# A change to a kernel

A Trainium2 kernel in raw Bass. Each change is traced through the code before it is run; then its result is given, and at the end why.

## The inputs

From the reference program:

~~~python
D_MODEL = 1024
BATCH = 1
SEQ = 512
DEPTH = 1
ATT_GROUPS = ((128, 1), (512, 4), (2048, 16))
N_ATT_GROUPS = 3
ATT_HEADS_PER_GROUP = 4
ATT_HEAD_DIM = 128
N_ATT_HEADS = N_ATT_GROUPS * ATT_HEADS_PER_GROUP
ATT_GROUP_WIDTH = ATT_HEADS_PER_GROUP * ATT_HEAD_DIM
ATT_BLOCK = 128
ML_HEADS = 8
ML_QK_DIM = 64
ML_V_DIM = 128
ML_QK_WIDTH = ML_HEADS * ML_QK_DIM
ML_V_WIDTH = ML_HEADS * ML_V_DIM
ML_CHUNK = 64
CONV_WIDTH = 4
D_FF = 4 * D_MODEL
N_BUCKETS = 32
MAX_DISTANCE = 2048
N_BRANCHES = 2
EPS = 1e-6
IN_SPLITS = (
    N_ATT_GROUPS * ATT_GROUP_WIDTH,
    N_ATT_GROUPS * ATT_GROUP_WIDTH,
    N_ATT_GROUPS * ATT_GROUP_WIDTH,
    ML_QK_WIDTH,
    ML_QK_WIDTH,
    ML_V_WIDTH,
    ML_V_WIDTH,
    ML_HEADS,
    ML_HEADS,
    N_BRANCHES * D_MODEL,
)
D_IN = sum(IN_SPLITS)
kernel_name = 'hybrid_dilated_attn_mlstm_block'
_drawn_inputs = setup_inputs
def setup_inputs(seed: int = 0) -> dict:
    key = jax.random.key(seed)
    ks = jax.random.split(key, 20)
    f32 = jnp.float32
    def w(k, shape, fan_in, gain=1.0):
        return jax.random.normal(k, shape, f32) * (gain * fan_in ** -0.5)
    def gain_vec(k, shape):
        return 1.0 + 0.02 * jax.random.normal(k, shape, f32)
    gate_bias_offset = jnp.stack([jnp.zeros((ML_HEADS,), f32),
                                  jnp.linspace(3.0, 6.0, ML_HEADS, dtype=f32)])
    return {
        'x': jax.random.normal(ks[0], (BATCH, SEQ, D_MODEL), f32),
        'c': jax.random.normal(ks[1], (BATCH, D_MODEL), f32),
        'w_ada': w(ks[2], (DEPTH, D_MODEL, 6 * D_MODEL), D_MODEL, 0.5),
        'b_ada': 0.02 * jax.random.normal(ks[3], (DEPTH, 6 * D_MODEL), f32),
        'norm1_g': gain_vec(ks[4], (DEPTH, D_MODEL)),
        'norm2_g': gain_vec(ks[5], (DEPTH, D_MODEL)),
        'w_in': w(ks[6], (DEPTH, D_MODEL, D_IN), D_MODEL),
        'b_if': gate_bias_offset + 0.1 * jax.random.normal(ks[7], (DEPTH, 2, ML_HEADS), f32),
        'conv_w': w(ks[8], (DEPTH, CONV_WIDTH, 2 * ML_QK_WIDTH), CONV_WIDTH),
        'conv_b': 0.02 * jax.random.normal(ks[9], (DEPTH, 2 * ML_QK_WIDTH), f32),
        'q_norm_g': gain_vec(ks[10], (DEPTH, ATT_HEAD_DIM)),
        'k_norm_g': gain_vec(ks[11], (DEPTH, ATT_HEAD_DIM)),
        'rel_bias': 0.5 * jax.random.normal(ks[12], (N_BUCKETS, N_ATT_HEADS), f32),
        'mlstm_norm_g': gain_vec(ks[13], (DEPTH, ML_V_WIDTH)),
        'w_att_out': w(ks[14], (DEPTH, ATT_GROUP_WIDTH, D_MODEL), ATT_GROUP_WIDTH),
        'w_ml_out': w(ks[15], (DEPTH, ML_V_WIDTH, D_MODEL), ML_V_WIDTH),
        'w_out': w(ks[16], (DEPTH, D_MODEL, D_MODEL), D_MODEL),
        'w_ff1': w(ks[17], (DEPTH, D_MODEL, D_FF), D_MODEL),
        'w_ff2': w(ks[18], (DEPTH, D_FF, D_MODEL), D_FF),
    }
def setup_inputs(seed=0):
    import zlib
    import numpy as np
    out = dict(_drawn_inputs(seed))
    spreads = {}
    factors = {'norm1_g': 8.0,
     'norm2_g': 6.129,
     'conv_b': 64.0,
     'q_norm_g': 8.0,
     'k_norm_g': 8.0,
     'rel_bias': 4.803,
     'mlstm_norm_g': 38.786}
    for name, (base, spread) in spreads.items():
        noise = np.random.default_rng([zlib.crc32(name.encode()), seed]).standard_normal(out[name].shape)
        drawn = base * np.exp(spread * noise) if base else spread * noise
        out[name] = __import__('jax').numpy.asarray(drawn.astype(out[name].dtype))
    for name, factor in factors.items():
        out[name] = (out[name] * factor).astype(out[name].dtype)
    return out
~~~

## The kernel

This version passes the check below. Parts that the changes do not touch are left out, as marked.

~~~python
from contextlib import ExitStack
import math
import numpy as np
import concourse.bass as bass
from concourse import mybir
ALU = mybir.AluOpType
ACT = mybir.ActivationFunctionType
AX = mybir.AxisListType
F32 = mybir.dt.float32
F32R = mybir.dt.float32r
P = 128
KB = 1024
SEQ = 512
D = 1024
DC = D // P
TT = SEQ // P
NBUCK = 32
MAXDIST = 2048
GROUPS = ((128, 1), (512, 4), (2048, 16))
NG = 3
AH = 4
DH = 128
MLH = 8
DK = 64
DV = 128
TAPS = 4
EPS = 1e-6
NEG = -1e30
C_AQ, C_AK, C_AV = 0, NG * AH * DH, 2 * NG * AH * DH
C_MQ = 3 * NG * AH * DH
C_MV = C_MQ + 2 * MLH * DK
C_MO = C_MV + MLH * DV
C_MI = C_MO + MLH * DV
C_MF = C_MI + MLH
C_GA = C_MF + MLH
C_GB = C_GA + D
TW = (3 * P - 1, 2 * P - 1, 2 * P - 1)
TO = (0, TW[0], TW[0] + TW[1])
TSUM = sum(TW)
U_CONV = 0
U_MO = 8
U_MV = 16
U_ATT = 24
U_YML = 60
U_YATT = 76
U_OUT = 92
U_FF = 100
RING = 4
NQ = 4
QU = 2 * DC
QT = QU // RING
WARM = 5
WARM2 = 2
def bucket_of(dist):
    exact = NBUCK // 2
    d = np.maximum(dist, exact).astype(np.float32)
    large = exact + (np.log(d / np.float32(exact)) / np.float32(math.log(MAXDIST / exact))
                     * np.float32(NBUCK - exact)).astype(np.int32)
    return np.where(dist < exact, dist, np.minimum(large, NBUCK - 1))
def bucket_one_hot():
    m = np.zeros((NBUCK + 1, TSUM), np.float32)
    for g, (window, dil) in enumerate(GROUPS):
        for x in range(TW[g]):
            delta = (2 * P - 1 if g == 0 else P - 1) - x
            if 0 <= delta <= window // dil:
                m[int(bucket_of(np.array(delta * dil))), TO[g] + x] = 1.0
            else:
                m[NBUCK, TO[g] + x] = NEG
    return m
def block_kernel(nc, x, c, w_ada, b_ada, norm1_g, norm2_g, w_in, b_if, conv_w, conv_b, q_norm_g, k_norm_g,
# ... lines 71 to 73 left out
    def at(name, kb, shape, dt=F32):
        off = base + int(kb * KB)
        assert off + 4 * int(np.prod(shape[1:])) <= limit, name
        return nc.alloc_sbuf_tensor_at(name, shape, dt, offset=off)
    xT = at("xT", 0, [P, DC, SEQ])
    wraw = at("wraw", 16, [P, RING, DC, P])
    whi = at("whi", 32, [P, RING, DC, P], F32R)
    wlo = at("wlo", 48, [P, RING, DC, P], F32R)
    uhi = at("uhi", 64, [P, DC, SEQ], F32R)
    ulo = at("ulo", 80, [P, DC, SEQ], F32R)
# ... lines 84 to 113 left out
    EW = (0, 512, 896, 1152, 1280)
# ... lines 115 to 160 left out
    CO = 204.25
# ... lines 162 to 183 left out
    N_VEC = 114
    ps = nc.alloc_psum_tensor("ps", [P, 8, 512], F32)
    f_dram = nc.dram_tensor("toeplitz_rows", (NG * AH, TSUM), F32)
    with ExitStack() as ctx:
        def sem(name):
            return ctx.enter_context(nc.semaphore(name))
# ... lines 190 to 202 left out
        w_lo_ready = sem("w_lo_ready")
        unit_done = sem("unit_done")
# ... lines 205 to 286 left out
        u2_lo = sem("u2_lo")
# ... lines 288 to 305 left out
            def cols_of(w, c0, kc=DC):
                return w[0:kc * P, c0:c0 + P].rearrange("(k p) n -> p k n", p=P), kc
# ... lines 308 to 324 left out
        def kchunks(u):
            return AH if U_YATT <= u < U_OUT and (u - U_YATT) % 2 else DC
        def taken(eng, u, turn=0):
            eng.wait_ge(bank_read[u % 2], u // 2 + 1 + RING // 2 * turn)
        diagonal = bass.AP(tensor=expd[:].tensor, offset=expd[:].offset, ap=[expd[:].ap[0], [SEQ + P, TT], [1, P]])
        block = ctx.enter_context(nc.Block())
        @block.sync
        def _(sp):
            sp.dma_start(crow[0:DC, :], c.rearrange("b (a p) -> (b a) p", p=P)).then_inc(c_in, 16)
            sp.dma_start(xtok[:], x[0].rearrange("(t p) d -> p t d", p=P)).then_inc(x_in, 16)
            def ada(i):
                if i >= 3:
                    sp.wait_ge(ada_accumulated, i - 2)
                g, k = divmod(i, 8)
                dst = adabuf if i < 16 else adabuf3
                sp.dma_start(dst[:, i % 3, :], w_ada[0, k * P:(k + 1) * P, 2 * D * g:2 * D * (g + 1)]).then_inc(
                    ada_in[i % 3], 16)
            def weights(u):
                if u >= RING:
                    sp.wait_ge(w_lo_ready, u - RING + 1)
                src, kc = slab(u)
                sp.dma_start(wraw[:, u % RING, 0:kc, :], src).then_inc(w_in_sem[u % RING], 16)
# ... lines 347 to 354 left out
            for u in range(RING):
                weights(u)
            for u in range(RING, U_FF):
                weights(u)
                if RING + 6 <= u < RING + 14:
                    ada(8 + u - RING - 6)
                if u == RING + 4:
# ... lines 362 to 365 left out
                    for g, (w, c0) in enumerate(((2 * P, 0), (P, 2 * P), (P, 3 * P))):
                        src = bass.AP(tensor=f_dram.ap().tensor, offset=g * AH * TSUM + TO[g],
                                      ap=[[1, P], [TSUM, AH], [1, w]])
                        sp.dma_start(stage[:, :, c0:c0 + w], src).then_inc(stage_in, 16)
                if U_YATT + 8 <= u < U_YATT + 16:
                    sp.wait_ge(unit_done, U_YATT)
                    ada(16 + u - U_YATT - 8)
            with sp.Fori(0, NQ) as q:
                for j in range(QU):
                    u = U_FF + j
                    sp.wait_ge(w_lo_ready, u - RING + 1 + QU * q)
                    if j < DC:
                        src = w_ff1[0][:, bass.ds(q * D + j * P, P)]
# ... lines 379 to 389 left out
        def _(pool):
# ... lines 391 to 399 left out
            pool.wait_ge(if_hi, 1)
            nc.gpsimd.tensor_tensor(iflo[:], ifraw[:], ifhi[:].bitcast(F32), ALU.subtract).then_inc(if_lo, 1)
            def low(u, turn=0):
                pool.wait_ge(w_hi_ready, u + 1 + RING * turn)
                kc, s = kchunks(u), u % RING
                nc.gpsimd.tensor_tensor(wlo[:, s, 0:kc, :], wraw[:, s, 0:kc, :], whi[:, s, 0:kc, :].bitcast(F32),
                                        ALU.subtract).then_inc(w_lo_ready, 1)
            pool.wait_ge(x_rstd, 1)
            for d in range(DC):
                nc.gpsimd.tensor_tensor(xn[:, d, :], xT[:, d, :], n1rs[:], ALU.mult).then_inc(xn_ready, 1)
                if d == 5:
                    low(0)
            def mask(h):
                pool.wait_ge(decay_diagonal, h + 1)
                nc.gpsimd.affine_select(out=diagonal, in_=diagonal, compare_op=ALU.is_ge, fill=0.0, base=0,
                                        pattern=[[0, TT], [1, P]], channel_multiplier=-1).then_inc(decay_masked, 1)
            def m_stack(h):
                own, other = (slice(DK * b, DK * b + DK) for b in (h % 2, 1 - h % 2))
                pool.wait_ge(stack_hi, h + 1)
                pool.wait_ge(w_lo_ready, U_MV + 4 + h)
                if h >= 1:
                    pool.wait_ge(decay_masked, h)
                k, q = mqk[own, 4 + h // 2, :], mqk[own, h // 2, :]
                khi, qhi = kst[h % 2][own, :].bitcast(F32), qst[h % 2][own, :].bitcast(F32)
                for n, (dst, src, hi) in enumerate(((kst[h % 2][other, :], k, khi), (qst[h % 2][other, :], q, qhi),
                                                    (qsw[h % 2][own, :], q, qhi))):
                    nc.gpsimd.tensor_tensor(dst, src, hi, ALU.subtract).then_inc(stack_lo, 1)
                    pool.wait_ge(stack_lo, 3 * h + n + 1)
            for u in range(1, U_ATT + RING):
                low(u)
                if u == U_MV + 3:
                    m_stack(0)
                if U_MV + 4 <= u:
                    mask(u - U_MV - 4)
                    if u < U_MV + 3 + MLH:
                        m_stack(u - U_MV - 3)
            for u0, u1 in ((U_ATT + RING, U_YATT), (U_YATT, U_OUT), (U_OUT, U_FF + RING)):
                with pool.Fori(0, (u1 - u0) // RING) as turn:
                    for i in range(RING):
                        low(u0 + i, turn)
            pool.wait_ge(x1_rstd, 1)
            for d in range(1, DC, 2):
                pool.wait_ge(x1_scaled, d + 1)
                nc.gpsimd.tensor_tensor(xa[:, d, :], xa[:, d, :], rs2[:], ALU.mult).then_inc(u2_odd, 1)
            for j in range(RING, QU):
                low(U_FF + j)
            with pool.Fori(1, NQ) as q:
                for j in range(QU):
                    low(U_FF + j, QT * q)
        @block.scalar
        def _(act):
            count = [0]
            def link(ins):
                count[0] += 1
                ins.then_inc(act_step, 1)
                act.wait_ge(act_step, count[0])
            def high(u, turn=0):
                act.wait_ge(w_in_sem[u % RING], 16 * (u // RING + 1) + 16 * turn)
                if u >= RING:
                    act.wait_ge(unit_done, u - RING + 1 + RING * turn)
                kc, s = kchunks(u), u % RING
                nc.scalar.copy(whi[:, s, 0:kc, :], wraw[:, s, 0:kc, :]).then_inc(w_hi_ready, 1)
            G = lambda u: ps[:, u % 2, :]
            def rows_of(a, r0, n):
                act.dma_start(vrows[r0:r0 + n, :], a).then_inc(vec_in, 16)
            rows_of(b_ada.rearrange("b (a p) -> (b a) p", p=P), K_BADA, 48)
            rows_of(norm1_g.rearrange("b (a p) -> (b a) p", p=P), K_N1, DC)
            rows_of(norm2_g.rearrange("b (a p) -> (b a) p", p=P), K_N2, DC)
            rows_of(conv_w[0].rearrange("t (a p) -> (t a) p", p=P), K_CW, TAPS * DC)
            rows_of(conv_b.rearrange("b (a p) -> (b a) p", p=P), K_CB, DC)
            rows_of(q_norm_g, K_QG, 1)
            rows_of(k_norm_g, K_KG, 1)
            rows_of(mlstm_norm_g.rearrange("b (a p) -> (b a) p", p=P), K_MG, DC)
            act.dma_start(onehot[:], one_hot).then_inc(oh_in, 16)
            act.wait_ge(if_zeroed, 1)
            act.dma_start(relb[0:NBUCK, :], rel_bias).then_inc(oh_in, 16)
            act.dma_start(bif[0:MLH, :], b_if[0, 0:1, :].rearrange("a h -> h a")).then_inc(bif_in, 16)
            act.dma_start(bif[32:32 + MLH, :], b_if[0, 1:2, :].rearrange("a h -> h a")).then_inc(bif_in, 16)
            nc.scalar.preload_act_table_set("natural_log_exp_and_others")
            act.wait_ge(c_transposed, 1)
            nc.scalar.activation(scE, ps[:, 7, 0:DC], ACT.Exp, scale=-1.0).then_inc(silu_exp, 1)
# ... lines 481 to 497 left out
            for u in range(RING - 1):
                high(u)
            act.wait_ge(ada_columns, 1)
            for d in range(DC):
                act.wait_ge(xn_ready, d + 1)
                nc.scalar.activation(uhi[:, d, :], xn[:, d, :], ACT.Identity, scale=a1[:, d:d + 1],
                                     bias=sh1[:, d:d + 1]).then_inc(u_hi, 1)
                if d == 1:
                    high(RING - 1)
            def after(u, turn=0, refill=True):
                act.wait_ge(unit_done, u + 1 + RING * turn)
                if refill:
                    high(u + RING, turn)
            def conv_sigmoid(u):
                act.wait_ge(conv_sum, u + 1)
                if u >= 1:
                    act.wait_ge(mqk_ready, u)
                nc.scalar.activation(csig[:], cacc[:, u % 2, :], ACT.Sigmoid).then_inc(conv_sigmoid_sem, 1)
            for u in range(U_CONV, U_MO):
                after(u)
                if u >= 2:
                    act.wait_ge(conv_sum, u - 1)
# ... lines 520 to 529 left out
            def m_stack(h):
                own, other = (slice(DK * b, DK * b + DK) for b in (h % 2, 1 - h % 2))
                act.wait_ge(mqk_ready, 5 + h // 2)
                if h >= 2:
                    act.wait_ge(mlstm_scores_done, 4 * (h - 1))
                nc.scalar.copy(kst[h % 2][own, :], mqk[own, 4 + h // 2, :])
                nc.scalar.copy(qst[h % 2][own, :], mqk[own, h // 2, :])
                nc.scalar.copy(qsw[h % 2][other, :], mqk[own, h // 2, :]).then_inc(stack_hi, 1)
# ... lines 538 to 547 left out
            def m_exp(h):
                if h >= 1:
                    act.wait_ge(mlstm_weights_ready, 4 * h)
                act.wait_ge(decay_clamped, h + 1)
                nc.scalar.activation(diagonal, dcl[:], ACT.Exp).then_inc(decay_diagonal, 1)
                for j in range(TT - 1):
                    last = nc.scalar.activation(expd[:, j, (j + 1) * P:], ps[:, 5, (j + 1) * P:SEQ], ACT.Exp,
                                                bias=eT[:, 0, j, h:h + 1])
                last.then_inc(decay_exp, 1)
            def m_high(h):
                act.wait_ge(h_gated, h + 1)
                nc.scalar.copy(hhi[:, h, :], hg[:]).then_inc(h_hi, 1)
            def m_norm(h):
                act.wait_ge(nq_copied, h + 1)
                for i in range(TT):
                    last = nc.scalar.activation(hn[:, i, :], ps[:, 6 + i // 2, (i % 2) * 256:(i % 2) * 256 + DV],
                                                ACT.Square, accum_out=ss[:, i:i + 1])
                last.then_inc(num_squares, 1)
                act.wait_ge(num_var, h + 1)
                link(nc.scalar.activation(nv, nv, ACT.Ln, scale=1.0 / DV, bias=small[:, 109:110]))
                nc.scalar.activation(nv, nv, ACT.Exp, scale=-0.5).then_inc(num_rstd, 1)
# ... lines 569 to 581 left out
            def exps(j):
                g = j % NG
                h = j // NG
                act.wait_ge(row_max_ready, j + 1)
                for t in range(TT):
                    lo = P if g == 0 and t == 0 else 0
                    w = 2 * P if g == 0 else P
                    last = nc.scalar.activation(prob[:, t, lo:w], sbias[:, t, lo:w], ACT.Exp,
                                                bias=stats[:, 0, g, t, h:h + 1], accum_out=stats[:, 1, g, t, h:h + 1])
                last.then_inc(probs_ready, 1)
            def o_copy(j):
                g, h = j % NG, j // NG
                dil = GROUPS[g][1]
                act.wait_ge(pv_done, j + 1)
                nc.scalar.copy(outT[:, j, :].rearrange("p (s r) -> p s r", r=dil),
                               ps[:, 7, :].rearrange("p (r s) -> p s r", r=dil)).then_inc(o_copied, 1)
            def rstd(n):
                act.wait_ge(qk_sumsq, n + 1)
                if n >= 2:
                    act.wait_ge(qk_normed, n - 1)
                link(nc.scalar.activation(rsb[:, n % 2, :], ps[:, 6, :], ACT.Ln, scale=1.0 / DH,
                                           bias=small[:, 109:110]))
                nc.scalar.activation(rsb[:, n % 2, :], rsb[:, n % 2, :], ACT.Exp, scale=-0.5).then_inc(qk_rstd, 1)
            for s in range(36):
                u = U_ATT + s
                j, part = divmod(s, 3)
                after(u)
                if part < 2:
                    n = 2 * j + part
# ... lines 611 to 629 left out
            for t in range(16):
                u = U_YML + t
                n, part = divmod(t, 2)
                if t == 5:
                    act.wait_ge(merge_diff, 1)
                    nc.scalar.activation(mrow[:], mrow[:], ACT.Exp).then_inc(merge_exp, 1)
                after(u)
                if t == 0:
                    o_copy(10)
# ... lines 639 to 641 left out
                if part == 0:
                    if n >= 1:
                        taken(act, u - 1)
                    nc.scalar.activation(gsig[:], G(u), ACT.Sigmoid).then_inc(bank_read[u % 2], 1)
                if t == 4:
                    nc.scalar.preload_act_table_set("natural_log_exp_and_others")
                if t >= 9 and t % 2 == 1:
                    h = (t - 9) // 2
                    act.wait_ge(att_ready, h + 1)
                    nc.scalar.copy(ahi[:, h, :], mtmp[:, 0, :]).then_inc(att_hi, 1)
            for t in range(16):
                u = U_YATT + t
                n, part = divmod(t, 2)
                after(u)
                if part == 0:
                    taken(act, u - 1)
                    nc.scalar.activation(gsig[:], G(u), ACT.Sigmoid).then_inc(bank_read[u % 2], 1)
                else:
                    act.wait_ge(y_ready, n + 1)
                    nc.scalar.copy(yhi[:, n, :], ybuf[:, n % 2, :]).then_inc(y_hi, 1)
            nc.scalar.preload_act_table_set("natural_log_exp_and_others")
            for n in range(DC):
                if n < DC - 1:
                    after(U_OUT + n)
                taken(act, U_OUT + n)
                if n >= 3:
                    act.wait_ge(squares_added, n - 2)
                dst = sq2[:, n % 2, :] if n else sqacc[:]
                nc.scalar.activation(dst, xT[:, n, :], ACT.Square).then_inc(x1_squared, 1)
            after(U_OUT + DC - 1)
            act.wait_ge(x1_sumsq, 1)
            link(nc.scalar.activation(rs2[:], ps[:, 6, :], ACT.Ln, scale=1.0 / D, bias=small[:, 109:110]))
            nc.scalar.activation(rs2[:], rs2[:], ACT.Exp, scale=-0.5).then_inc(x1_rstd, 1)
            for d in range(DC):
                act.wait_ge((u2_even, u2_odd)[d % 2], d // 2 + 1)
                nc.scalar.activation(uhi[:, d, :], xa[:, d, :], ACT.Identity, bias=sh2[:, d:d + 1]).then_inc(u2_hi, 1)
            def quarter(q, first=False, last=False):
                for j in range(DC):
                    u = U_FF + j
                    after(u, QT * q)
                    if j >= 2 or not first:
                        act.wait_ge(hdn_lo, j - 1 + DC * q)
                    nc.scalar.activation(rbuf[:, j % 2, :], G(u), ACT.Relu).then_inc(bank_read[u % 2], 1)
                    taken(act, u, QT * q)
                    nc.scalar.activation(hhi[:, j, :], rbuf[:, j % 2, :], ACT.Square).then_inc(hdn_hi, 1)
                for j in range(DC):
                    after(U_FF + DC + j, QT * q, refill=not last or j < DC - RING)
                    if last and j >= 1:
                        n = j - 1
                        act.wait_ge(x2_transposed, n + 1)
                        if n >= 2:
                            act.wait_ge(out_done[n % 2], 16 * (n // 2))
                        nc.scalar.copy(obuf[:, n % 2],
                                       ps[:, 4 + n % 2, :].rearrange("p (t d) -> p t d", t=TT)).then_inc(
                            out_tile, 1)
            quarter(0, first=True)
            with act.Fori(1, NQ - 1) as q:
                quarter(q)
            quarter(NQ - 1, last=True)
            act.wait_ge(x2_transposed, DC)
            act.wait_ge(out_done[1], 16 * (DC // 2 - 1))
            nc.scalar.copy(obuf[:, 1], ps[:, 5, :].rearrange("p (t d) -> p t d", t=TT)).then_inc(out_tile, 1)
        @block.vector
        def _(dve):
            count = [0]
            V = nc.vector
            def link(ins):
                count[0] += 1
                ins.then_inc(dve_step, 1)
                dve.wait_ge(dve_step, count[0])
            G = lambda u: ps[:, u % 2, :]
            V.memset(relb[32:33, :], 1.0).then_inc(if_zeroed, 1)
            V.memset(ifraw[:], 0.0).then_inc(if_zeroed, 1)
            V.memset(ones[:], 1.0).then_inc(consts_set, 1)
            V.memset(selr[:].bitcast(F32), 0.0)
            dve.wait_ge(consts_set, 1)
            link(V.tensor_copy(onesr[:], ones[:]))
            dve.wait_ge(identity_made, 1)
            V.tensor_copy(selr[0:MLH, :], ident[0:MLH, 0:MLH])
            link(V.tensor_copy(selr[32:32 + MLH, :], ident[32:32 + MLH, 32:32 + MLH]))
            V.memset(small[:, 109:110], EPS).then_inc(consts_set, 1)
            V.memset(bias2[:], NEG).then_inc(consts_set, 1)
            dve.wait_ge(silu_exp, 1)
            link(V.tensor_scalar(scE, scE, 1.0, None, ALU.add))
            link(V.reciprocal(scE, scE))
            V.tensor_tensor(sc, ps[:, 7, 0:DC], scE, ALU.mult).then_inc(silu_ready, 1)
            dve.wait_ge(silu_ready, 1)
            def ada(i):
                dve.wait_ge(ada_in[i % 3], 16 * (i // 3 + 1))
                if i >= 1:
                    dve.wait_ge(ada_accumulated, i)
                g, k = divmod(i, 8)
                dst = (ada1, ada2, ada3)[g][:]
                src = (adabuf, adabuf, adabuf3)[g][:, i % 3, :]
                if k == 0:
                    V.tensor_scalar(dst, src, sc[:, k:k + 1], None, ALU.mult).then_inc(ada_accumulated, 1)
                else:
                    V.scalar_tensor_tensor(out=dst, in0=src, scalar=sc[:, k:k + 1], in1=dst,
                                           op0=ALU.mult, op1=ALU.add).then_inc(ada_accumulated, 1)
            for i in range(8):
                ada(i)
            dve.wait_ge(vec_columns, 1)
            V.tensor_scalar(qgs, cols[:, K_QG:K_QG + 1], DH ** -0.5, None, ALU.mult)
            dve.wait_ge(ada_transposed, 1)
            link(V.tensor_tensor(adac[:, 0:16], ps[:, 7, 0:16], cols[:, K_BADA:K_BADA + 16], ALU.add))
# ... lines 747 to 750 left out
            for d in range(DC):
# ... lines 752 to 756 left out
                dve.wait_ge(u_hi, d + 1)
                V.tensor_tensor(ulo[:, d, :], n1t[:, d % 2, :], uhi[:, d, :].bitcast(F32), ALU.subtract).then_inc(
                    u_lo, 1)
            V.memset(rows[0:8, 2, :], 1.0)
# ... lines 761 to 765 left out
            z, az = rows[32:40, 0, :], rows[32:40, 1, :]
            link(V.tensor_scalar(z, ps[32:40, 2, :], bif[32:40, :], None, ALU.add))
            V.scalar_tensor_tensor(out=az, in0=z, scalar=-1.0, in1=z, op0=ALU.mult, op1=ALU.max).then_inc(lf_abs, 1)
            link(V.tensor_scalar(rows[0:8, 0, :], ps[0:8, 2, :], bif[0:8, :], None, ALU.add))
            link(V.tensor_scalar(z, z, 0.0, None, ALU.min))
            dve.wait_ge(lf_log, 1)
            link(V.tensor_tensor(rows[0:8, 1, :], z, az, ALU.subtract))
# ... lines 773 to 775 left out
            link(V.scalar_tensor_tensor(out=rows[0:8, 2, :], in0=csum[:], scalar=-1.0, in1=rows[0:8, 1, :],
                                        op0=ALU.mult, op1=ALU.subtract))
            link(V.tensor_scalar(negM[0:MLH, :], rows[0:8, 1, :], -1.0, None, ALU.mult))
            V.scalar_tensor_tensor(out=negM[32:32 + MLH, :], in0=rows[0:8, 1, :], scalar=-1.0,
                                   in1=negM[0:MLH, :].bitcast(F32), op0=ALU.mult, op1=ALU.subtract).then_inc(
                                       rows_ready, 1)
            def silu_mul(u):
                dve.wait_ge(conv_sigmoid_sem, u + 1)
                V.scalar_tensor_tensor(out=mqk[:, u, :], in0=cacc[:, u % 2, :], scalar=1.0 if u < 4 else DK ** -0.5,
                                       in1=csig[:], op0=ALU.mult, op1=ALU.mult).then_inc(mqk_ready, 1)
            for u in range(U_CONV, U_MO):
# ... lines 787 to 792 left out
                for t in range(TAPS - 1):
                    ins = V.scalar_tensor_tensor(out=cacc[:, u % 2, :], in0=cpad[:, u % 2, t:t + SEQ], scalar=cw(t),
                                                 in1=cacc[:, u % 2, :], op0=ALU.mult, op1=ALU.add)
                    if t < TAPS - 2:
                        link(ins)
                ins.then_inc(conv_sum, 1)
                if u >= 1:
                    silu_mul(u - 1)
# ... lines 801 to 821 left out
            def m_gate(h):
                dve.wait_ge(h_transposed, h + 1)
                if h >= 1:
                    dve.wait_ge(h_hi, h)
                    dve.wait_ge(h_lo, h)
                V.scalar_tensor_tensor(out=hg[:], in0=ps[:, 4, :], scalar=cols[:, K_MG + h:K_MG + h + 1],
                                       in1=mo[:, h, :], op0=ALU.mult, op1=ALU.mult).then_inc(h_gated, 1)
            def m_low(h):
                dve.wait_ge(h_gated, h + 1)
                dve.wait_ge(h_hi, h + 1)
                V.tensor_tensor(hlo[:, h, :], hg[:], hhi[:, h, :].bitcast(F32), ALU.subtract).then_inc(h_lo, 1)
            def m_clamp(h):
                dve.wait_ge(negM_broadcast, h + 1)
                if h >= 1:
                    dve.wait_ge(decay_diagonal, h)
                for j in range(TT):
                    last = V.tensor_scalar(dcl[:, j, :], ps[:, 5, j * P:(j + 1) * P], eT[:, 0, j, h:h + 1], 0.0,
                                           ALU.add, ALU.min)
                last.then_inc(decay_clamped, 1)
            def m_weights(h, j):
                bank, c0 = ((2, 0), (3, 0), (2, 0), (3, 384))[j]
                w = SEQ - j * P
                dve.wait_ge(mlstm_scores_done, 4 * h + (1, 3, 4, 3)[j])
                dve.wait_ge(decay_masked, h + 1)
                dve.wait_ge(decay_exp, h + 1)
                if h >= 2:
                    dve.wait_ge(mlstm_numerator_done, h - 1)
                V.tensor_tensor(wts[:, h % 2, EW[j]:EW[j + 1]], ps[:, bank, c0:c0 + w],
                                expd[:, j, j * P:], ALU.mult).then_inc(mlstm_weights_ready, 1)
            def m_vext(h):
                dve.wait_ge(mv_transposed, h + 1)
                if h >= 2:
                    dve.wait_ge(mlstm_numerator_done, h - 1)
                V.tensor_copy(vext[:, h % 2, :, 0:DV], ps[:, 4, :].rearrange("p (t d) -> p t d", t=TT)).then_inc(
                    v_ready, 1)
# ... lines 857 to 885 left out
            def scores(j):
# ... lines 887 to 890 left out
                if g == 0:
                    S = ps[:, 2:4, :].rearrange("p b (i w) -> p (b i) w", w=2 * P)
# ... lines 893 to 897 left out
                else:
                    S = ps[:, 2, :].rearrange("p (i w) -> p i w", w=P)
                    b = (bias1 if g == 1 else bias2)[:, h:h + 1, :]
                    link(V.tensor_tensor(sbias[:, :, 0:P], S, b.to_broadcast([P, TT, P]), ALU.add))
                    link(V.tensor_reduce(mx, sbias[:, :, 0:P], AX.X, ALU.max))
                V.tensor_scalar(stats[:, 0, g, :, h], mx, -1.0, None, ALU.mult).then_inc(row_max_ready, 1)
            def normed(n):
                j, part = divmod(n, 2)
                dil = GROUPS[j % NG][1]
                dve.wait_ge(qk_rstd, n + 1)
                if j >= 1:
                    dve.wait_ge(scores_done, j)
                dst, gain = ((qn, qgs), (kn, cols[:, K_KG:K_KG + 1]))[part]
                view = lambda a: a.rearrange("p (s r) -> p s r", r=dil)
                V.scalar_tensor_tensor(out=dst[:].rearrange("p (r s) -> p s r", r=dil), in0=view(qf[:, part, :]),
                                       scalar=gain, in1=view(rsb[:, part, :]), op0=ALU.mult, op1=ALU.mult).then_inc(
                    qk_normed, 1)
            def sq_low(n):
                u = U_ATT + 3 * (n // 2) + n % 2
                taken(dve, u)
                if n >= 1:
                    dve.wait_ge(qk_sumsq, n)
                link(V.tensor_tensor(sqf[:], qf[:, n % 2, :], qf[:, n % 2, :], ALU.mult))
                V.tensor_tensor(sqlo[:], sqf[:], sqhi[:, n % 2, :].bitcast(F32), ALU.subtract).then_inc(squares_lo, 1)
                dve.wait_ge(squares_lo, n + 1)
            def v_copy(j):
                u = U_ATT + 3 * j + 2
                dil = GROUPS[j % NG][1]
                dve.wait_ge(unit_done, u + 1)
                if j >= 1:
                    dve.wait_ge(v_transposed, j)
                V.tensor_copy(vTp[:].rearrange("p (r s) -> p s r", r=dil),
                              G(u).rearrange("p (s r) -> p s r", r=dil)).then_inc(bank_read[u % 2], 1)
            def v_tok(j):
                dve.wait_ge(v_transposed, j + 1)
                if j >= 2:
                    dve.wait_ge(pv_done, j - 1)
                V.tensor_copy(vtok[:, j % 2], ps[:, 4, :].rearrange("p (t d) -> p t d", t=TT)).then_inc(v_tokens, 1)
            def p_copy(j):
                n = 7 if j % NG == 0 else 4
                dve.wait_ge(probs_transposed, j + 1)
                if j >= 1:
                    dve.wait_ge(pv_done, j)
                V.tensor_copy(probT[:, 0:n, :],
                              ps[:, 4:6, :].rearrange("p b (i w) -> p (b i) w", w=P)[:, 0:n]).then_inc(probsT_ready, 1)
            for s in range(36):
# ... lines 944 to 959 left out
                if part == 2:
                    v_copy(j)
                    normed(2 * j + 1)
                    if j >= 1:
                        p_copy(j - 1)
            def turn(g):
                dil = GROUPS[g][1]
                dve.wait_ge(stats_turned, g + 1)
                for dst, b in ((mrow, 2 + 2 * g), (lrow, 3 + 2 * g)):
                    last = V.tensor_copy(dst[:, g, :].rearrange("p (s r) -> p s r", r=dil),
                                         ps[0:AH, b, :].rearrange("p (r s) -> p s r", r=dil))
                last.then_inc(stats_rows, 1)
            def weigh_exponents():
                dve.wait_ge(stats_rows, NG)
                link(V.tensor_tensor(mtop[:], mrow[:, 0], mrow[:, 1], ALU.min))
                link(V.tensor_tensor(mtop[:], mtop[:], mrow[:, 2], ALU.min))
                V.tensor_tensor(mrow[:], mtop[:].unsqueeze(1).to_broadcast([AH, NG, SEQ]), mrow[:],
                                ALU.subtract).then_inc(
                    merge_diff, 1)
            def weigh_sum():
                dve.wait_ge(merge_exp, 1)
                link(V.tensor_tensor(lrow[:], lrow[:], mrow[:], ALU.mult))
                link(V.tensor_tensor(mtop[:], lrow[:, 0], lrow[:, 1], ALU.add))
                link(V.tensor_tensor(mtop[:], mtop[:], lrow[:, 2], ALU.add))
                link(V.reciprocal(mrec[:], mtop[:]))
                link(V.tensor_tensor(mrow[:], mrow[:], mrec[:].unsqueeze(1).to_broadcast([AH, NG, SEQ]), ALU.mult))
                link(V.memset(mrr[:].bitcast(F32), 0.0))
            def weigh_split():
                link(V.tensor_copy(mrr[0:AH], mrow[:]))
                V.tensor_tensor(mrr[32:32 + AH], mrow[:], mrr[0:AH].bitcast(F32), ALU.subtract).then_inc(
                    merge_weights, 1)
# ... lines 991 to 1004 left out
            for t in range(16):
                u = U_YML + t
                n, part = divmod(t, 2)
                if part == 1:
                    dve.wait_ge(unit_done, u + 1)
                    taken(dve, u - 1)
                    V.tensor_tensor(yml[:, n, :], G(u), gsig[:], ALU.mult).then_inc(bank_read[u % 2], 1)
# ... lines 1012 to 1031 left out
            for n in range(DC):
                u = U_YATT + 2 * n + 1
                dve.wait_ge(unit_done, u + 1)
                taken(dve, u - 1)
                yb = ybuf[:, n % 2, :]
# ... lines 1037 to 1051 left out
            for n in range(DC):
                u = U_OUT + n
                dve.wait_ge(unit_done, u + 1)
                V.scalar_tensor_tensor(out=xT[:, n, :], in0=G(u), scalar=gate1[:, n:n + 1], in1=xT[:, n, :],
                                       op0=ALU.mult, op1=ALU.add).then_inc(bank_read[u % 2], 1)
                taken(dve, u)
                V.tensor_scalar(xa[:, n, :], xT[:, n, :], a2[:, n:n + 1], None, ALU.mult).then_inc(x1_scaled, 1)
                if 1 <= n < DC - 1:
                    dve.wait_ge(x1_squared, n + 1)
# ... lines 1061 to 1063 left out
            for d in range(DC + 2):
                if d < DC and d % 2 == 0:
                    V.tensor_tensor(xa[:, d, :], xa[:, d, :], rs2[:], ALU.mult).then_inc(u2_even, 1)
                if d >= 2:
                    k = d - 2
                    dve.wait_ge(u2_hi, k + 1)
                    V.scalar_tensor_tensor(out=ulo[:, k, :], in0=xa[:, k, :], scalar=sh2[:, k:k + 1],
                                           in1=uhi[:, k, :].bitcast(F32), op0=ALU.add, op1=ALU.subtract).then_inc(
                        u2_lo, 1)
            with dve.Fori(0, NQ) as q:
# ... lines 1074 to 1081 left out
                for j in range(DC):
                    u = U_FF + DC + j
                    dve.wait_ge(unit_done, u + 1 + QU * q)
                    taken(dve, u - QU, QT * q)
                    V.scalar_tensor_tensor(out=xT[:, j, :], in0=G(u), scalar=gate2[:, j:j + 1], in1=xT[:, j, :],
                                           op0=ALU.mult, op1=ALU.add).then_inc(bank_read[u % 2], 1)
        @block.tensor
        def _(pe):
            T = nc.tensor
# ... lines 1091 to 1095 left out
            for d in range(DC):
# ... lines 1097 to 1101 left out
                if d >= 1:
                    pe.wait_ge(x_squared, d)
                    T.matmul(ps[:, 6, :], ones[:], n1sq[:, (d - 1) % 2, :], start=d == 1, stop=False).then_inc(
                        x_sumsq, 1)
            pe.wait_ge(x_squared, DC)
            T.matmul(ps[:, 6, :], ones[:], n1sq[:, (DC - 1) % 2, :], start=False, stop=True).then_inc(x_sumsq, 1)
            pe.wait_ge(vec_in, 16 * 8)
            T.transpose(ps[:, 4, 0:N_VEC], vrows[0:N_VEC, :], ident[0:N_VEC, 0:N_VEC]).then_inc(vec_transposed, 1)
# ... lines 1110 to 1114 left out
            def keep_warm(n):
                for _ in range(n):
                    T.matmul(ps[:, 3, :], ones[:], xT[:, 0, :], start=True, stop=True)
# ... lines 1118 to 1124 left out
            for k in range(DC):
                pe.wait_ge(u_lo, k + 1)
                for bank, hi, lo, done in ((2, ifhi[:, k, :], iflo[:, k, :], if_product),
                                           (0, whi[:, 0, k, :], wlo[:, 0, k, :], unit_done)):
                    if k == 0 and bank == 0:
                        pe.wait_ge(w_lo_ready, 1)
                    T.matmul(ps[:, bank, :], hi, uhi[:, k, :], start=k == 0, stop=False)
                    T.matmul(ps[:, bank, :], hi, ulo[:, k, :], start=False, stop=False)
                    last = T.matmul(ps[:, bank, :], lo, uhi[:, k, :], start=False, stop=k == DC - 1)
                    if k == DC - 1:
                        last.then_inc(done, 1)
            def unit(u, mhi, mlo, ready=None, amid=None, turn=0):
                pe.wait_ge(w_lo_ready, u + 1 + RING * turn)
                if u >= 2:
                    taken(pe, u - 2, turn)
                kc, s, b = kchunks(u), u % RING, u % 2
                for k in range(kc):
                    if ready is not None:
                        pe.wait_ge(ready[0], ready[1] + k + 1)
                    T.matmul(ps[:, b, :], whi[:, s, k, :], mhi[:, k, :], start=k == 0, stop=False)
                    T.matmul(ps[:, b, :], whi[:, s, k, :], mlo[:, k, :], start=False, stop=False)
                    last = T.matmul(ps[:, b, :], wlo[:, s, k, :], mhi[:, k, :], start=False, stop=k == kc - 1)
                    if amid:
                        amid(k)
                last.then_inc(unit_done, 1)
            for u in range(U_CONV + 1, U_MO):
                unit(u, uhi, ulo)
# ... lines 1152 to 1173 left out
            def columns(g, k, k0):
                if not k0 <= k < k0 + 4:
                    return
                if k == k0:
                    pe.wait_ge(ada_accumulated, 8 * (g + 1))
                for i in range(4 * (k - k0), 4 * (k - k0) + 4):
                    last = T.matmul(ps[:, 7, 16 * g + i:16 * g + i + 1], (ada2, ada3)[g - 1][:, i * P:(i + 1) * P],
                                    ones[:, 0:1], start=True, stop=True)
                if k == k0 + 3:
                    last.then_inc(ada_transposed, 1)
            def m_scores(h, j):
                bank, c0 = ((2, 0), (3, 0), (2, 0), (3, 384))[j]
                w = SEQ - j * P
                if j == 2:
                    pe.wait_ge(mlstm_weights_ready, 4 * h + 1)
                k = kst[h % 2][:, j * P:(j + 1) * P]
                T.matmul(ps[:, bank, c0:c0 + w], k, qst[h % 2][:, j * P:], start=True, stop=False)
                T.matmul(ps[:, bank, c0:c0 + w], k, qsw[h % 2][:, j * P:], start=False, stop=True).then_inc(
                    mlstm_scores_done, 1)
            def m_turn(h):
                pe.wait_ge(hn_ready, h + 1)
                for t in range(TT):
                    last = T.transpose(ps[:, 4, t * P:(t + 1) * P], hn[:, t, :], ident[:])
                last.then_inc(h_transposed, 1)
            def m_num(h):
                pe.wait_ge(mlstm_weights_ready, 4 * (h + 1))
                pe.wait_ge(v_ready, h + 1)
                if h >= 1:
                    pe.wait_ge(hn_ready, h)
                for i in range(TT):
                    for j in range(i + 1):
                        c0 = EW[j] + (i - j) * P
                        last = T.matmul(ps[:, 6 + i // 2, (i % 2) * 256:(i % 2) * 256 + DV + 1],
                                        wts[:, h % 2, c0:c0 + P],
                                        vext[:, h % 2, j, :], start=j == 0, stop=j == i)
                last.then_inc(mlstm_numerator_done, 1)
            for h in range(MLH):
                def amid(k, h=h):
                    if h == 0:
                        columns(1, k, DC - 4)
                    elif k == 2:
                        m_scores(h - 1, 2)
# ... lines 1216 to 1242 left out
            def v_turn(j):
                taken(pe, U_ATT + 3 * j + 2)
                if j >= 1:
                    pe.wait_ge(probsT_ready, j)
                for t in range(TT):
                    last = T.transpose(ps[:, 4, t * P:(t + 1) * P], vTp[:, t * P:(t + 1) * P], ident[:])
                last.then_inc(v_transposed, 1)
# ... lines 1250 to 1262 left out
            def p_turn(j):
                pe.wait_ge(probs_ready, j + 1)
                pe.wait_ge(v_tokens, j + 1)
                slot = 0
                for t in range(TT):
                    for half in ((0, 1) if j % NG == 0 and t else (1,)):
                        c0 = half * P if j % NG == 0 else 0
                        last = T.transpose(ps[:, 4 + slot // 4, (slot % 4) * P:(slot % 4 + 1) * P],
                                           prob[:, t, c0:c0 + P], ident[:])
                        slot += 1
                last.then_inc(probs_transposed, 1)
            def p_v(j):
                pe.wait_ge(probsT_ready, j + 1)
                if j >= 1:
                    pe.wait_ge(o_copied, j)
                for t in range(TT):
                    o = ps[:, 7, t * P:(t + 1) * P]
                    if j % NG == 0 and t:
                        T.matmul(o, vtok[:, j % 2, t - 1], probT[:, 2 * t - 1], start=True, stop=False)
                        last = T.matmul(o, vtok[:, j % 2, t], probT[:, 2 * t], start=False, stop=True)
                    else:
                        last = T.matmul(o, vtok[:, j % 2, t], probT[:, t if j % NG else 0], start=True, stop=True)
                last.then_inc(pv_done, 1)
            def sumsq(n):
                taken(pe, U_ATT + 3 * (n // 2) + n % 2)
                if n >= 1:
                    pe.wait_ge(qk_rstd, n)
                else:
                    pe.wait_ge(hn_ready, MLH)
                pe.wait_ge(squares_lo, n + 1)
                T.matmul(ps[:, 6, :], onesr[:], sqhi[:, n % 2, :], start=True, stop=False)
                T.matmul(ps[:, 6, :], onesr[:], sqlo[:], start=False, stop=True).then_inc(qk_sumsq, 1)
            def last_scores(k):
                if k == 2:
                    m_scores(MLH - 1, 2)
            for s in range(36):
                j, part = divmod(s, 3)
                unit(U_ATT + s, uhi, ulo, amid=last_scores if s == 0 else None)
                if s == 0:
                    m_turn(6)
                    m_num(7)
                if s == 1:
                    pe.wait_ge(h_gated, 7)
                    m_turn(7)
                if part == 0 and j >= 1:
                    if j == 1:
                        pe.wait_ge(h_gated, 8)
                    v_turn(j - 1)
                    scores(j - 1)
                if part == 0 and j >= 2:
                    p_v(j - 2)
                if part == 1:
# ... lines 1315 to 1319 left out
            for t in range(16):
                n, part = divmod(t, 2)
                if part == 0:
                    unit(U_YML + t, uhi, ulo)
                else:
                    unit(U_YML + t, hhi, hlo, (h_lo, 0) if t == 1 else None)
                if t == 0:
                    v_turn(11)
# ... lines 1328 to 1333 left out
                if t == 4:
                    pe.wait_ge(o_copied, NG * AH)
                    for g in range(NG):
# ... lines 1337 to 1339 left out
                                                ident[:], start=True, stop=True)
                        last.then_inc(stats_turned, 1)
                if t >= 8 and t % 2 == 0:
                    h = (t - 8) // 2
                    pe.wait_ge(merge_weights, 1)
                    if h:
                        pe.wait_ge(broadcast_read, h)
                    for g in range(NG):
                        last = T.matmul(ps[:, 4 + g, :], selr[0:32 + AH, h:h + 1].to_broadcast([32 + AH, P]),
                                        mrr[:, g, :], start=True, stop=True)
                    last.then_inc(weights_broadcast, 1)
            def y_att(first, turn):
                for i in range(RING):
                    if i % 2 == 0:
                        unit(U_YATT + i, uhi, ulo, turn=turn)
                    else:
                        unit(U_YATT + i, ahi, alo, (att_lo, 0) if first and i == 1 else None, turn=turn)
            y_att(True, 0)
            with pe.Fori(1, (U_OUT - U_YATT) // RING) as turn:
                y_att(False, turn)
            for n in range(DC):
                unit(U_OUT + n, yhi, ylo, (y_lo, 0) if n == 0 else None,
                     amid=(lambda k: columns(2, k, 0)) if n == 1 else None)
            pe.wait_ge(squares_added, DC - 2)
            T.matmul(ps[:, 6, :], ones[:], sqacc[:], start=True, stop=False)
            pe.wait_ge(x1_squared, DC)
            T.matmul(ps[:, 6, :], ones[:], sq2[:, (DC - 1) % 2, :], start=False, stop=True).then_inc(x1_sumsq, 1)
            keep_warm(4)
            def x_turn(n):
                taken(pe, U_FF + 56 + n)
                if n >= 2:
                    pe.wait_ge(out_tile, n - 1)
                for t in range(TT):
                    last = T.transpose(ps[:, 4 + n % 2, t * P:(t + 1) * P], xT[:, n, t * P:(t + 1) * P], ident[:])
                last.then_inc(x2_transposed, 1)
            def quarter(q, first=False, last=False):
                for j in range(DC):
                    unit(U_FF + j, uhi, ulo, (u2_lo, 0) if first and j == 0 else None, turn=QT * q)
                for j in range(DC):
                    unit(U_FF + DC + j, hhi, hlo, (hdn_lo, DC * q) if j == 0 else None, turn=QT * q)
                    if last and j >= 1:
                        x_turn(j - 1)
            quarter(0, first=True)
            with pe.Fori(1, NQ - 1) as q:
                quarter(q)
            quarter(NQ - 1, last=True)
            x_turn(DC - 1)
_INS = ['x', 'c', 'w_ada', 'b_ada', 'norm1_g', 'norm2_g', 'w_in', 'b_if', 'conv_w', 'conv_b', 'q_norm_g', 'k_norm_g',
        'rel_bias', 'mlstm_norm_g', 'w_att_out', 'w_ml_out', 'w_out', 'w_ff1', 'w_ff2']
_OUTS = [((1, SEQ, D), 'float32')]
def kernel(**inputs):
    import numpy as _np
    import concourse.bacc as _bacc
    from concourse import mybir as _mybir
    from concourse.bass_utils import run_bass_kernel_spmd as _run
    nc = _bacc.Bacc("TRN2", target_bir_lowering=False, num_devices=1)
    arrays, args = {}, []
    data = [(name, _np.ascontiguousarray(inputs[name])) for name in _INS] + [("one_hot", bucket_one_hot())]
    for name, a in data:
        arrays[f"in_{name}_dram"] = a
        args.append(nc.dram_tensor(f"in_{name}_dram", a.shape, _mybir.dt.from_np(a.dtype), kind="ExternalInput").ap())
    for i, (shape, dtype) in enumerate(_OUTS):
        dt = _mybir.dt.from_np(_np.dtype(dtype))
        args.append(nc.dram_tensor(f"out_{i}_dram", shape, dt, kind="ExternalOutput").ap())
    block_kernel(nc, *args)
    r = _run(nc, [arrays], core_ids=[0])
    got = tuple(r.results[0][f"out_{i}_dram"] for i in range(len(_OUTS)))
    return got[0]
~~~

## The check

Each version is built for the chip and then run in the instruction-level simulator with its race detector on. The run must end, and the outputs must be finite and agree with the reference within bounds. A version can fail by a data race, a semaphore race, a deadlock, NaN or inf, wrong values, a read of memory that it has not written, or a refusal by the build. The simulator fills memory that was never written with NaN and refuses most reads of bytes that still belong to an earlier tile.

## Change 1, to the kernel above

~~~diff
--- before.py
+++ after.py
@@ -433,15 +433,17 @@
                     mask(u - U_MV - 4)
                     if u < U_MV + 3 + MLH:
                         m_stack(u - U_MV - 3)
-            for u0, u1 in ((U_ATT + RING, U_YATT), (U_YATT, U_OUT), (U_OUT, U_FF + RING)):
+            for u0, u1 in ((U_ATT + RING, U_YATT), (U_YATT, U_OUT), (U_OUT, U_FF)):
                 with pool.Fori(0, (u1 - u0) // RING) as turn:
                     for i in range(RING):
                         low(u0 + i, turn)
+            for j in range(RING - 1):
+                low(U_FF + j)
             pool.wait_ge(x1_rstd, 1)
             for d in range(1, DC, 2):
                 pool.wait_ge(x1_scaled, d + 1)
                 nc.gpsimd.tensor_tensor(xa[:, d, :], xa[:, d, :], rs2[:], ALU.mult).then_inc(u2_odd, 1)
-            for j in range(RING, QU):
+            for j in range(RING - 1, QU):
                 low(U_FF + j)
             with pool.Fori(1, NQ) as q:
                 for j in range(QU):
@@ -678,10 +680,11 @@
             def quarter(q, first=False, last=False):
                 for j in range(DC):
                     u = U_FF + j
-                    after(u, QT * q)
+                    act.wait_ge(unit_done, u + 1 + QU * q)
                     if j >= 2 or not first:
                         act.wait_ge(hdn_lo, j - 1 + DC * q)
                     nc.scalar.activation(rbuf[:, j % 2, :], G(u), ACT.Relu).then_inc(bank_read[u % 2], 1)
+                    high(u + RING, QT * q)
                     taken(act, u, QT * q)
                     nc.scalar.activation(hhi[:, j, :], rbuf[:, j % 2, :], ACT.Square).then_inc(hdn_hi, 1)
                 for j in range(DC):
@@ -1373,8 +1376,21 @@
                     last = T.transpose(ps[:, 4 + n % 2, t * P:(t + 1) * P], xT[:, n, t * P:(t + 1) * P], ident[:])
                 last.then_inc(x2_transposed, 1)
             def quarter(q, first=False, last=False):
-                for j in range(DC):
-                    unit(U_FF + j, uhi, ulo, (u2_lo, 0) if first and j == 0 else None, turn=QT * q)
+                if first:
+                    for k in range(DC):
+                        pe.wait_ge(u2_lo, k + 1)
+                        for u in (U_FF, U_FF + 1):
+                            if k == 0:
+                                pe.wait_ge(w_lo_ready, u + 1)
+                                taken(pe, u - 2)
+                            hi, lo, b = whi[:, u % RING, k, :], wlo[:, u % RING, k, :], u % 2
+                            T.matmul(ps[:, b, :], hi, uhi[:, k, :], start=k == 0, stop=False)
+                            T.matmul(ps[:, b, :], hi, ulo[:, k, :], start=False, stop=False)
+                            last = T.matmul(ps[:, b, :], lo, uhi[:, k, :], start=False, stop=k == DC - 1)
+                            if k == DC - 1:
+                                last.then_inc(unit_done, 1)
+                for j in range(2 if first else 0, DC):
+                    unit(U_FF + j, uhi, ulo, turn=QT * q)
                 for j in range(DC):
                     unit(U_FF + DC + j, hhi, hlo, (hdn_lo, DC * q) if j == 0 else None, turn=QT * q)
                     if last and j >= 1:
~~~

### Trace

1. Hunks in order.
 - Pool: the third range of the `low` loop ends at `U_FF` (100) instead of `U_FF + RING` (104). `low(100)`, `low(101)`, `low(102)` follow as straight code. `low(103)` moves behind the `u2_odd` products. Touches `wlo`, `whi`, `wraw` slots 0..3, `w_hi_ready`, `w_lo_ready`, `xa`, `rs2`.
 - Scalar `quarter`: `after(u, QT*q)` is split. The `unit_done` wait stays first, and `high(u + RING, QT*q)` moves behind the Relu, before `taken` and the Square. Touches `rbuf`, banks 0/1, `whi`, `w_in_sem`.
 - Tensor `quarter`: in the first quarter, units 100 and 101 are interleaved by k into banks 0 and 1; the remaining units start at j=2 without a `ready` argument. Touches `u2_lo`, `w_lo_ready`, `bank_read`, `unit_done`.

2. Pool trip counts. (28,76) gives 12 turns, (76,92) gives 4, (92,100) gives 2, so `low` has run for 92..99 when the loop ends. Then come 100, 101, 102, then `range(3,16)`, which gives 103..115. The following `Fori(1, NQ)` continues at 116 in effect, since `low(100, 4)` waits `w_hi_ready >= 101 + 16`. No unit is skipped or repeated, and `w_lo_ready` still equals u+1 after each unit u.

3. Can Pool hang in `low(102)` ahead of `x1_rstd`? It needs `w_hi_ready >= 103`. The scalar queue runs `after(U_OUT + n)` for n=0..6, giving `high(96)`..`high(102)`, and the last of these waits `unit_done >= 99`. All of that precedes `x1_sumsq`. `high(103)` comes from `after(99)`, also before the rstd. None of these waits for `u2_odd`, `u2_hi` or `low(103)`, so this place has no cycle.

4. Does anyone need `low(103)` before `u2_odd`? The sync queue waits `w_lo_ready >= u - 3`: u=103 needs 100, u=106 needs 103, u=107 needs 104. Only the load of u=107 is held longer. The scalar engine uses it in `high(107)`, after unit 103 is done, so nothing upstream of the Pool products depends on it. Pool waits `x1_scaled >= d+1`, up to 8, which the vector queue raises while reading units 92..99. The chain goes forward only.

5. Slot 3 bytes at the late `low(103)`: it writes `wlo[:,3]`, last read by unit 99. `w_hi_ready >= 104` comes from `high(103)`, which waited `unit_done >= 100`. It reads `wraw[:,3]`, which the sync queue overwrites for u=107 only at `w_lo_ready >= 104`, and `whi[:,3]`, which `high(107)` overwrites only at `unit_done >= 104`, behind the tensor wait on `w_lo_ready >= 104`. All three orders hold through semaphores.

6. Tensor, first trip k=0: wait `u2_lo >= 1`. For u=100: `w_lo_ready >= 101`, then `taken(98)`, i.e. `bank_read[0] >= 50`; three matmuls into bank 0 with `start` on the first. For u=101: `w_lo_ready >= 102`, `bank_read[1] >= 50`, three into bank 1. The thresholds are the ones `unit` would have used: 98//2+1 = 99//2+1 = 50. They are raised by the vector reads of units 98 and 99, so neither bank is overwritten while it is read.

7. Do two open accumulation groups disturb each other's written bits? The Trainium skill's PSUM page says a first matmul clears bits over its own 2 KiB bank only. `ps[:, 0, :]` and `ps[:, 1, :]` are each 512 fp32, one whole bank. At k=0 bank 1's start clears bank 1 alone; at k=4 all six matmuls accumulate; at k=7 each `lo` matmul carries `stop`. Every unit sums the same 24 products, in unchanged order within its bank.

8. Completion counts. Unit 100's last matmul raises `unit_done` to 101 and unit 101's raises it to 102. Both are attached to matmuls, and the tensor engine page says matmuls complete in program order. So `unit_done >= 101` means bank 0 is finished. Bank 1 may still be written by unit 101's last three matmuls when the Relu reads bank 0; the banks differ, so no collision arises.

9. Removed `ready` for units 102 on. In the old form it was given only at j=0, waiting `u2_lo` 1..8 as k advanced. The new loop waits up to 8 before unit 102. Each `u2_lo` increment is on a vector op that waited `u2_hi >= k+1`, so `uhi` is covered as well as `ulo`. `uhi[:,k]` and `ulo[:,k]` for k=7 are read only after the eighth wait.

10. Unit 102: `w_lo_ready >= 103` comes from `low(102)`, before the Pool rstd wait. `taken(100)` needs `bank_read[0] >= 51`, from the first Relu. Unit 103 needs `w_lo_ready >= 104`, issued by Pool behind its own four `u2_odd` products, all complete by the time `u2_lo` reaches 8. Unit 104 needs 105: `high(104)`, then `low(104)`. `high(104)` sits behind Relu 100, which waits only `unit_done >= 101` in the first quarter.

11. Scalar numbers. Old `after(u, 4q)` waited u+1+4·4q; new is u+1+16q, equal. `high(104, 0)` waits `w_in_sem[0] >= 16*27` and `unit_done >= 101`; the load of u=104 waited `w_lo_ready >= 101`. For the last quarter, q=3, j=7: `unit_done >= 156`, then `high(111, 12)` needs `unit_done >= 156` as well. Met.

12. Could the Relu, now ahead of the refill, wait on something that needs the refill? Its extra wait is `hdn_lo >= j-1+8q`. With q=1, j=2 it is 9, so the vector queue must have finished units 108..115 of quarter 0 and then one low part. The scalar queue has already seen `unit_done` for the first units of quarter 1, so the tensor engine is past 115. The `hdn_lo` producer lines are left out and unchanged; the vector lines printed wait on `unit_done` and `bank_read` from past units, and Squares 0 and 1 are already issued. At q=3, j=7 the wait is 30, again for a Square (j=5) two back. The held refill u+4 is for a unit four ahead, so it cannot feed that wait.

13. `rbuf` between Relu and Square: `high` writes only `whi`, and `taken(act, u, QT*q)` still stands directly ahead of the Square, waiting on the Relu's own increment (51 for u=100). The `whi` slot u%4 being refilled was read by unit u, already done. The read-after-write stays guarded.

14. Weighing. No increment is lost, no threshold moved, and each relocated access keeps its producer wait. The riskiest new access is the tensor engine holding both banks open while `u2_lo` trickles in; `taken(pe, u - 2)` at k=0 and the per-bank zero region close it. The likeliest hang, Pool blocking in `low(102)`, closes with `after(U_OUT + 6)` preceding `x1_sumsq`. Address overlaps of `xa` and `rbuf` are not printed, but their use is ordered as before apart from `low(103)`, whose slot is dedicated. The forecast is a pass.

Verdict before the run: it passes the check (chance of passing: 93 in 100).

### Result

The version deadlocked.

~~~text
DeadlockException: Deadlock detected!
simulate(): machine quiescent with 15 timeline(s) still parked — deadlock:
  Core 0: ACT waits for PE, PE waits for ACT.
  The program has branches, so an instruction said to be still to come may never run.
  Core 0: ACT is stuck at I-2115 (EventSemaphore, just before kernel.py:463): unit_done (Sem114) is 110 and must be >= 111. PE I-7507 (Matmult, kernel.py:1149) would add 1, but comes 28 instructions after I-7478, where PE is stuck; 37 more instructions would add to it.
  Core 0: PE is stuck at I-7478 (Matmult, kernel.py:1376): bank0_read (Sem219) is 55 and must be >= 79. ACT I-2152 (Activation, kernel.py:686) would add 1, but comes 16 instructions after I-2115, where ACT is stuck; 11 more instructions would add to it.
  Core 0: PL is stuck at I-843 (TensorTensor, kernel.py:405): w_hi_ready (Sem112) is 114 and must 
~~~

## Trying a fix

PE has `unit_done` at 110, so unit 109 (j=1 of the second half of quarter 0) is its latest, and it parks at the transpose of `x_turn`, kernel.py:1376. The wanted 79 is `taken(pe, U_FF + 56 + n)` at n=0: 156 // 2 + 1. `bank0_read` is 55, unit 108's read. ACT waits for 111, unit 110, which stands behind that transpose. `x_turn` belongs to the last quarter alone. The added line `last = T.matmul(...)` stands in the body of `quarter`, where `last` is a parameter; with `first=True` the name becomes a matmul object, which is true, so `if last and j >= 1` holds. The PL line is cut off after 114. A repair must leave the parameter untouched; another name for the matmul does so at the source. The printed scalar `quarter` never assigns `last`.

~~~diff
--- before.py
+++ after.py
@@ -1387,7 +1387,7 @@
                             T.matmul(ps[:, b, :], hi, uhi[:, k, :], start=k == 0, stop=False)
                             T.matmul(ps[:, b, :], hi, ulo[:, k, :], start=False, stop=False)
-                            last = T.matmul(ps[:, b, :], lo, uhi[:, k, :], start=False, stop=k == DC - 1)
+                            product = T.matmul(ps[:, b, :], lo, uhi[:, k, :], start=False, stop=k == DC - 1)
                             if k == DC - 1:
-                                last.then_inc(unit_done, 1)
+                                product.then_inc(unit_done, 1)
                 for j in range(2 if first else 0, DC):
                     unit(U_FF + j, uhi, ulo, turn=QT * q)
~~~

With `product` holding the matmul, `last` stays False in quarter 0, so no `x_turn` is emitted there and unit 110 follows unit 109. `x2_transposed` then counts only the eight calls of the last quarter. The patch adds no semaphore or memory. What remains is a fault in the interleaved units, the later `low(103)` or the later refill that the deadlock could hide; their printed waits and counts agree, so a pass is much the likelier result. Chance of passing: 94 in 100.

The patched version passed the check.

The run confirms that the flag was the fault and that behind it hid no second one that the check finds; the patched version was not run on a chip. The vector lines that raise `hdn_lo`, on which the Relu ahead of the refill waits, are left out, so for that wait the pass rests on the run and not on the printed code. The rename cures it, adds no ordering and gives up nothing of the change. Each hunk was run only together with the others. The forecast's "only the eight calls of the last quarter" is inexact: seven stand in it, and `x_turn(DC - 1)` follows it. The printed code shows no other place to mend.

## Why change 1 failed

The deciding rule is Python scoping: a parameter is a local name, and an assignment to it that runs in the function body changes what each later test of it in that call reads. Before the change, nothing in the tensor queue's `quarter` assigned `last`; the handles of the same name in `unit` and `x_turn` are local to those functions.

A chip would hang too: the wait is in the program and cannot be met, and the Trainium skill's page on debugging hangs lists unsatisfiable semaphore waits as a cause.

The trace in hindsight. Step 1 listed the third hunk without its closing context line `if last and j >= 1:` or the `x_turn(j - 1)` that the kernel prints under it, and no step visited them. Steps 6 to 10 followed the matmuls and their counts while treating `last` as a mere handle. The printed signature `def quarter(q, first=False, last=False)` and the later test showed that the name was not free.

Step 14's "No increment is lost, no threshold moved" missed an added wait, added transposes and added `x2_transposed` increments in quarter 0. Its "likeliest hang", Pool in `low(102)`, was the wrong place, although step 3's argument for that place stands. Step 12 took the tensor queue's arrival past unit 115 for granted; in the failing version it stops after unit 109.

The semaphore recounts in steps 2, 6 and 11 hold.

To carry over. When a change pastes a loop body into a Python function that emits instructions, check each name it assigns against the function's parameters and its later tests; here a handle named `last` turned on a branch meant only for the final quarter.
